# A change to a kernel

A Trainium2 kernel in Tile. Each change is traced through the code before it is run; then its result is given, and at the end why.

## The inputs

From the reference program:

~~~python
D_MODEL = 1024
BATCH = 1
SEQ = 128
DEPTH = 2
DEC_BATCH = 1
DEC_SEQ = 512
PAST_LEN = 128
GRID_W = 64
HEAD_DIM = 64
N_HEADS_A = 16
N_KV_A = 4
WINDOW = 128
BLOCK = 128
N_HEADS_B = 16
WIN_R = 8
WIN_C = 16
D_FF = 2816
CONV_W = 3
ROPE_BASE = 10000.0
EPS = 1e-6
SCALE = HEAD_DIM ** -0.5
N_A = (DEPTH + 1) // 2
N_B = DEPTH // 2
kernel_name = 'hybrid_prefix_diffusion_step'
_drawn_inputs = setup_inputs
def setup_inputs(seed: int = 0) -> dict:
    key = jax.random.key(seed)
    ks = jax.random.split(key, 26)
    f32 = jnp.float32
    def nrm(k, shape, scale):
        return jax.random.normal(k, shape, f32) * scale
    qkv_a = (N_HEADS_A + 2 * N_KV_A) * HEAD_DIM
    qkv_b = 3 * N_HEADS_B * HEAD_DIM
    return {
        'x_prompt': nrm(ks[0], (BATCH, SEQ, D_MODEL), 1.0),
        'x_sample': nrm(ks[1], (DEC_BATCH, DEC_SEQ, D_MODEL), 1.0),
        'cache_k_a': nrm(ks[2], (DEC_BATCH, N_A, PAST_LEN, N_KV_A, HEAD_DIM), 1.0),
        'cache_v_a': nrm(ks[3], (DEC_BATCH, N_A, PAST_LEN, N_KV_A, HEAD_DIM), 1.0),
        'cache_k_b': nrm(ks[4], (DEC_BATCH, N_B, PAST_LEN, N_HEADS_B, HEAD_DIM), 1.0),
        'cache_v_b': nrm(ks[5], (DEC_BATCH, N_B, PAST_LEN, N_HEADS_B, HEAD_DIM), 1.0),
        'c': nrm(ks[6], (DEC_BATCH, D_MODEL), 1.0),
        'c_ctx': nrm(ks[7], (D_MODEL,), 1.0),
        'norm_attn_w': 1.0 + nrm(ks[8], (DEPTH, D_MODEL), 0.05),
        'norm_ffn_w': 1.0 + nrm(ks[9], (DEPTH, D_MODEL), 0.05),
        'w_ada': nrm(ks[10], (DEPTH, D_MODEL, 6 * D_MODEL), D_MODEL ** -0.5),
        'b_ada': nrm(ks[11], (DEPTH, 6 * D_MODEL), 0.02),
        'w_qkv_a': nrm(ks[12], (N_A, D_MODEL, qkv_a), D_MODEL ** -0.5),
        'q_norm_a': 1.0 + nrm(ks[13], (N_A, HEAD_DIM), 0.05),
        'k_norm_a': 1.0 + nrm(ks[14], (N_A, HEAD_DIM), 0.05),
        'sink_a': nrm(ks[15], (N_A, N_HEADS_A), 0.5),
        'w_o_a': nrm(ks[16], (N_A, N_HEADS_A * HEAD_DIM, D_MODEL), (N_HEADS_A * HEAD_DIM) ** -0.5),
        'w_qkv_b': nrm(ks[17], (N_B, D_MODEL, qkv_b), D_MODEL ** -0.5),
        'q_norm_b': 1.0 + nrm(ks[18], (N_B, HEAD_DIM), 0.05),
        'k_norm_b': 1.0 + nrm(ks[19], (N_B, HEAD_DIM), 0.05),
        'rpb_b': nrm(ks[20], (N_B, N_HEADS_B, 2 * WIN_R - 1, 2 * WIN_C - 1), 0.5),
        'w_o_b': nrm(ks[21], (N_B, N_HEADS_B * HEAD_DIM, D_MODEL), (N_HEADS_B * HEAD_DIM) ** -0.5),
        'w_up': nrm(ks[22], (DEPTH, D_MODEL, 2 * D_FF), D_MODEL ** -0.5),
        'conv_w': nrm(ks[23], (DEPTH, CONV_W, 2 * D_FF), 0.5),
        'conv_b': nrm(ks[24], (DEPTH, 2 * D_FF), 0.02),
        'w_down': nrm(ks[25], (DEPTH, D_FF, D_MODEL), D_FF ** -0.5),
    }
def setup_inputs(seed=0):
    import zlib
    import numpy as np
    out = dict(_drawn_inputs(seed))
    spreads = {}
    factors = {'q_norm_a': 8.0, 'sink_a': 64.0, 'q_norm_b': 8.0, 'conv_b': 4.026}
    for name, (base, spread) in spreads.items():
        noise = np.random.default_rng([zlib.crc32(name.encode()), seed]).standard_normal(out[name].shape)
        drawn = base * np.exp(spread * noise) if base else spread * noise
        out[name] = __import__('jax').numpy.asarray(drawn.astype(out[name].dtype))
    for name, factor in factors.items():
        out[name] = (out[name] * factor).astype(out[name].dtype)
    return out
~~~

## The kernel

This version passes the check below. Parts that the changes do not touch are left out, as marked.

~~~python
from contextlib import ExitStack
from itertools import chain
import numpy as np
import concourse.bass as bass
import concourse.tile as tile
from concourse import bass_utils, mybir
from concourse.masks import make_identity
F32 = mybir.dt.float32
F32R = mybir.dt.float32r
AF = mybir.ActivationFunctionType
OP = mybir.AluOpType
AX = mybir.AxisListType
PSUM = bass.MemoryType.PSUM
DRAM = bass.MemoryType.DRAM
P = 128
D = 1024
NS = 512
T = 640
NT = 5
HD = 64
NF = 22
# ... lines 22 to 33 stand in the diff
B_LAG = 18
N_DVE = (3,)
# ... lines 36 to 42 stand in the diff
class Trunk:
# ... lines 44 to 50 stand in the diff
        if space is not None:
            kw["space"] = space
        if space is not DRAM:
            kw["reuse_waits"] = "tile"
# ... lines 55 to 57 left out
    def setup(self):
        nc, I = self.nc, self.I
        cp = self.cp = self.pool(self.top, "const")
        self.sm = self.pool(self.top, "small", bufs=4)
        self.ap = self.pool(self.top, "act", bufs=8)
# ... lines 63 to 70 stand in the diff
        self.identr = cp.tile([P, P], F32R, name="identr")
        nc.vector.tensor_copy(self.identr, self.ident)
        self.normw = cp.tile([P, 2, 2, 8], F32, name="normw")
        nc.sync.dma_start(self.normw, I["normw"])
        self.bcol = cp.tile([P, 2, 48], F32, name="bcol")
        nc.sync.dma_start(self.bcol, I["bcol"])
# ... lines 77 to 86 stand in the diff
        self.act_pin = ld
    def dep(self, ins, on):
        self.tc.add_manual_dep(
            ins.ins, on.ins.name,
            mybir.DependencyInfo(mybir.DependencyClass.NoSync, mybir.DependencyReason.DATA),
            reason="order")
    def dma(self, out, in_):
        i = self.nc.sync.dma_start(out, in_)
        if self.dma_chain:
            self.tc.keep_in_program_order(i)
        return i
    def mm(self, out, lhsT, rhs, start, stop):
        i = self.nc.tensor.matmul(out, lhsT, rhs, start=start, stop=stop)
        if self.chain:
            self.tc.keep_in_program_order(i)
        return i
    def tr(self, out, in_, idn):
        i = self.nc.tensor.transpose(out, in_, idn)
        if self.chain:
            self.tc.keep_in_program_order(i)
        return i
    def load_w(self, src, n, pool, lo_eng=None, stage=None, pin=False):
        nc = self.nc
        size = self.w_size
        if isinstance(pool, tuple):
            hi, lo = pool
        else:
            hi, lo = (pool.tile([P, size], F32R, name=nm, tag=nm, bufs=self.w_bufs)[:, 0:n] for nm in ("whi", "wlo"))
        if isinstance(stage, bass.AP):
            st = stage
        else:
            sp, tag, bufs = stage or (pool, "wst", self.wst_bufs)
            st = sp.tile([P, size], F32, name="wst", tag=tag, bufs=bufs)[:, 0:n]
        self.dma(st, src)
        i = nc.scalar.activation(hi, st, AF.Copy)
        if pin:
# ... lines 123 to 210 stand in the diff
        ss = self.sm.tile([P, 1], F32, name="nss", tag="nss")
        nc.scalar.activation(xn, x, AF.Square, accum_out=ss)
        nc.vector.tensor_scalar(xn, x, self.rsqrt(ss, 1, D), None, op0=OP.mult)
        for h in range(2):
            ps = self.psp.tile([P, 4, P], F32, name="ps_nt", tag="sp"[h], bufs=2)
            for c in range(4):
                self.tr(ps[:, c], xn[:, (4 * h + c) * P:(4 * h + c + 1) * P], self.ident)
            dst = xT[h][:, :, t * P:(t + 1) * P]
            if h == 0:
                nc.scalar.activation(dst, ps, AF.Copy)
            else:
                nc.vector.tensor_copy(dst, ps)
    def first_post(self, xT, hT, h, a, b, lo_eng, pin=False):
        nc = self.nc
        A = self.abA[(0, 0)]
        for lo, hi, j in ((a, min(b, NS), 0), (max(a, NS), b, 1)):
            if lo < hi:
                for c in range(4):
                    f = 4 * h + c
                    v = xT[h][:, c, lo:hi]
                    i = nc.vector.tensor_scalar(v, v, A[:, j, f:f + 1], self.mcol[0][:, j, f:f + 1], op0=OP.mult,
                                                op1=OP.add)
                    if pin:
                        self.tc.keep_in_program_order(i)
        v, d = xT[h][:, :, a:b], [hT[p][h][:, :, a:b] for p in range(2)]
        nc.scalar.activation(d[0], v, AF.Copy)
        lo_eng.tensor_tensor(d[1], v, _f(d[0]), OP.subtract)
    def ada_scale(self, l, s, a=0, b=8):
        if a == 0:
            self.abA[(l, s)] = self.cp.tile([P, 2, 8], F32, name=f"abA{l}{s}")
# ... lines 241 to 245 left out
        g = self.xp.tile([P, 2, D], F32, name=f"gate{l}{s}", tag="gate", bufs=1)
# ... lines 247 to 251 left out
        for _ in self.rsqrt_steps(ss, n, d, out):
# ... lines 253 to 280 left out
        nc.vector.tensor_scalar(xn, x, self.rsqrt(ss, 1, D), None, op0=OP.mult)
# ... lines 282 to 292 left out
    def norm_post(self, ps, xn, l, s, t, hT, perm=False, lo_eng=None):
# ... lines 294 to 296 left out
        A = self.abA[(l, s)]
# ... lines 298 to 314 left out
    def mm3(self, out, lh, ll, rh, rl, first, last):
        mm = self.mm
# ... lines 317 to 319 left out
    def qkv(self, hT, W, t, post, ps=None):
# ... lines 321 to 332 left out
    def load_group(self, name, g, W=None, t=None, pin=False, lo_eng=None):
        which = range(4) if t is None else {0: (0,), 1: (1,), 4: (2, 3)}[t]
# ... lines 335 to 358 left out
    def o_first(self, l, wo, of, xsrc, xdst):
# ... lines 360 to 362 left out
        W = self.load_o(wo, 0)
# ... lines 364 to 379 left out
    def x_update(self, ps, x, t, h, gate, pool_add=True):
# ... lines 381 to 386 left out
    def proj_part(self, hl, W, xs, t, gate):
        hi, lo = hl
        n = len(W)
        sl = slice(t * P, (t + 1) * P)
        for h in range(2):
            ps = self.psp.tile([P, 512], F32, name="ps_dn", tag="dn", bufs=2)
            cs = slice(h * 512, (h + 1) * 512)
            for k in range(n):
                self.mm3(ps, hi[:, k, sl], lo[:, k, sl], W[k][0][:, cs], W[k][1][:, cs], k == 0, k == n - 1)
            self.x_update(ps, xs[t], t, h, gate)
            yield h
    def a_setup(self, pin=False):
        nc, I, mp = self.nc, self.I, self.mp
# ... lines 400 to 410 left out
        wr = mp.tile([P, 2, 2, HD], F32, name="wrowA")
# ... lines 412 to 435 left out
        nc, mp = self.nc, self.mp
        st = {}
# ... lines 438 to 451 left out
        ps = self.psp.tile([P, 512], F32, name="ps_tr", tag="tr", bufs=1)
# ... lines 453 to 456 left out
    def a_place(self, st, t):
# ... lines 458 to 462 left out
        pt = self.psp.tile([P, 512], F32, name="ps_tr", tag="tr", bufs=1)
# ... lines 464 to 470 left out
        nc, mp = self.nc, self.mp
# ... lines 472 to 513 left out
    A_WIN = {0: (0, 3, 384, (0, 1, 5)), 1: (0, 4, 128, (0, 1, 5, 2)), 2: (128, 4, 128, (1, 5, 2, 3)),
             3: (256, 3, 0, (5, 2, 3)), 4: (640, 1, 0, (4,))}
    def a_score(self, st, g, b, sc):
        nc, mp = self.nc, self.mp
        k0, nb, m0, blocks = self.A_WIN[b]
# ... lines 519 to 551 left out
    def a_pv(self, st, g, b, sc, of):
        nc, mp = self.nc, self.mp
        k0, nb, m0, blocks = self.A_WIN[b]
# ... lines 555 to 559 left out
        for i in range(nb + lag):
# ... lines 561 to 565 left out
            if i < nb:
                pp = self.psp.tile([P, 512], F32, name="ps_p", tag="p", bufs=2)
                for h in range(4):
                    self.tr(pp[:, h * P:(h + 1) * P], sc[h][:, i * P:(i + 1) * P], self.ident)
                ph, pl = (x[:, self.ring % 5] for x in self.ptr)
                self.ring += 1
                nc.scalar.activation(ph, pp, AF.Copy)
                nc.vector.tensor_tensor(pl, pp, _f(ph), OP.subtract)
                pts.append((ph, pl))
            if i < nb + lag - 1:
                yield
# ... lines 577 to 579 left out
        nc.scalar.activation(dst, po3[0:64], AF.Copy)
        nc.vector.tensor_tensor(dst, dst, po3[64:128], OP.add)
        yield
    KU_B = {0: (1,), 1: (3,), 2: (5,), 3: (0, 6), 4: (8,), 5: (2, 4, 7)}
    def b_scratch(self, r):
# ... lines 585 to 588 left out
        if r < 8:
            self.dma(self.toep[:, r].rearrange("h (u k) -> h u k", k=8), self.I["rpbp"][:, :, 7 - r:15 - r])
        else:
            qc = r - 8
            self.dma(self.btab[qc * 8:qc * 8 + 8],
                              self.toep.rearrange("h r u -> r h u")[:, :, (15 - qc) * 8:(15 - qc) * 8 + 256])
    def b_setup(self):
        nc, I, mp = self.nc, self.I, self.mp
        self.qTr = self.ap.tile([P, 2, 2, T], F32R, name="qTr", tag="act")
        self.hsb = self.ap.tile([P, NT, 3, P], F32R, name="hsb", tag="act")
        self.ring = 0
        self.maskB = mp.tile([P, 3, 2, P], F32, name="maskB")
        nc.sync.dma_start(self.maskB, I["maskB"])
# ... lines 602 to 610 stand in the diff
        nc, mp, I = self.nc, self.mp, self.I
        st = {"h": [None, None], "n": 0}
        st["y"] = mp.tile([P, NT, 4, HD], F32, name="yb", tag="yb", bufs=2)
        st["v"] = mp.tile([P, 2, 6, P], F32R, name="vb", tag="vb", bufs=self.vb_bufs)
        st["kvc"] = kvc = mp.tile([P, 2, 2, HD], F32, name="kvc", tag="kvc", bufs=1)
        nc.sync.dma_start(kvc[:, 0], I["ckb"][:, 2 * G:2 * G + 2])
        nc.sync.dma_start(kvc[:, 1], I["cvb"][:, 2 * G:2 * G + 2])
        st["kc"] = kc = mp.tile([P, 2, 2, HD], F32R, name="kcb", tag="kcb", bufs=2)
        self.tc.keep_in_program_order(nc.scalar.activation(kc[:, :, 0], kvc[:, 0], AF.Copy))
        nc.gpsimd.tensor_tensor(kc[:, :, 1], kvc[:, 0], _f(kc[:, :, 0]), OP.subtract)
        self.split_v(st["v"][:, :, 5], kvc[:, 1], nc.gpsimd, pin=True)
        return st
    def b_post(self, st, G, t, ps):
# ... lines 624 to 631 stand in the diff
        if t == 4:
            vo = self.sm.tile([P, 2, HD], F32, name="kvo", tag="kvo", bufs=1)
            nc.scalar.activation(vo, ps[:, 256:384].rearrange("p (h d) -> p h d", d=HD), AF.Copy)
        ss = self.sm.tile([P, 8], F32, name="ssa", tag="ssa")
        nc.vector.tensor_reduce(out=ss[:, 0:4], in_=sq.rearrange("p (h d) -> p h d", d=HD), axis=AX.X, op=OP.add)
        r = self.rsqrt(ss[:, 0:4], 4, HD)
        (nc.vector if G < Y_DVE_GROUPS else nc.gpsimd).tensor_tensor(y, y, r[:, :, None].to_broadcast([P, 4, HD]), OP.mult)
# ... lines 639 to 641 left out
    def b_head(self, st, e):
        nc, mp = self.nc, self.mp
# ... lines 644 to 646 left out
        def split(a, b):
            assert st["n"] >= b
            n = b - a
            yq = y[:, a:b, e][:, :, None, :].to_broadcast([P, n, 2, HD])
            yk = y[:, a:b, 2 + e]
            q0, q1 = (hs[:, a:b, i].rearrange("p t (a d) -> p t a d", a=2) for i in range(2))
            nc.scalar.activation(q0, yq, AF.Copy)
            nc.scalar.activation(hs[:, a:b, 2, 0:HD], yk, AF.Copy)
# ... lines 655 to 660 left out
        hd["qT"], hd["kT"], hd["ready"], hd["blocks"] = qT, kT, False, 0
        hd["ph"] = mp.tile([P, 13, P], F32R, name="phb", tag="phb", bufs=self.ptb_bufs)
        hd["pl"] = mp.tile([P, 13, P], F32R, name="plb", tag="plb", bufs=self.ptb_bufs)
        yield
# ... lines 665 to 693 left out
    B_WIN = {0: (0, 0, (0, 1, 2)), 1: (1, 6, (0, 2, 1)), 2: (3, 6, (0, 2, 1)), 3: (5, 3, (0, 1, 2))}
    BV = ((0, 2, 1, 0), (6, 9, 2, 1), (3, 5, 1, 2))
    def b_bias(self, h, w):
# ... lines 697 to 700 left out
        b2 = self.base.rearrange("p (u k) -> p u k", u=2)
        self.nc.gpsimd.tensor_tensor(self.bv[:, a:z:step], self.maskB[:, m], b2, OP.subtract)
    def b_score(self, st, i):
        nc, mp = self.nc, self.mp
        assert st["ready"]
        qT, kT = st["qT"], st["kT"]
        ps = self.psp.tile([P, 512], F32, name="ps_s", tag="s", bufs=2)
        m = self.sm.tile([P, 1], F32, name="bm", tag="bm")
        l = self.sm.tile([P, 1], F32, name="bl", tag="bl")
        if i < 4:
            u0, b0, order = self.B_WIN[i]
            out, n = ps[:, 0:384], 384
            rhs = kT[:, u0:u0 + 3].rearrange("p u k -> p (u k)")
        else:
            out, n, order = ps[:, 0:256], 128, (0,)
# ... lines 716 to 745 left out
        st = sts[G]["h"][e]
# ... lines 747 to 754 left out
        for kb, out, sel in jobs:
# ... lines 756 to 773 left out
    def up(self, hT, W, out):
        ps = self.psp.tile([P, 1024], F32, name="ps_up", tag="up", bufs=3)
        out.append(ps[:, 192:832])
        w = 1024 if len(W) == 1 else 768
        for h in range(2):
            o = ps[:, 192 + h * 320:512 + h * 320]
            sl = slice(h * 320, (h + 1) * 320)
            for c in range(8):
# ... lines 782 to 784 left out
                mm = self.mm
# ... lines 786 to 789 left out
    def conv(self, u, f, pool):
# ... lines 791 to 794 left out
        for a, b in ((0, NS), (NS, T)):
            nc.vector.scalar_tensor_tensor(z[:, a + 1:b], u[:, a:b - 1], w[:, 0:1], z[:, a + 1:b], op0=OP.mult, op1=OP.add)
            nc.vector.scalar_tensor_tensor(z[:, a:b - 1], u[:, a + 1:b], w[:, 2:3], z[:, a:b - 1], op0=OP.mult, op1=OP.add)
        return z
    def ffn(self, l, hT, xs, groups, first, ahead, after):
        nc, fp = self.nc, self.fp
        gate = None
        f = 0
        for gi, n in enumerate(groups):
            gh = self.ap.tile([P, 4, T], F32R, name="gh", tag="act")
            gl = self.ap.tile([P, 4, T], F32R, name="gl", tag="act")
            for k in range(n):
                zz = []
                for ff in (f + k, f + k + NF):
                    if first:
                        u = first.pop(0)
                    else:
                        u = []
                        w = ahead.pop(0) if ahead else self.load_w(self.I["wup"][l, ff], 1024, self.wp)
                        for _ in self.up(hT, [w], u):
                            pass
                    zz.append(self.conv(u[0], ff, fp))
                    after("up")
                silu = nc.scalar.activation(zz[0], zz[0], AF.Silu)
                nc.vector.tensor_tensor(zz[0], zz[0], zz[1], OP.mult)
                nc.scalar.activation(gh[:, k], zz[0], AF.Copy)
                nc.gpsimd.tensor_tensor(gl[:, k], zz[0], _f(gh[:, k]), OP.subtract)
            last = gi == len(groups) - 1
            if last:
                self.pin_exp(silu)
            W = [self.load_w(self.I["wdown"][l, f + k], 1024, self.wp) for k in range(n)]
            f += n
            if gate is None:
                gate = self.load_gate(l, 1)
            if last:
# ... lines 830 to 840 stand in the diff
        k.setup()
        adactx = top.enter_context(ExitStack())
        k.adp = k.pool(adactx, "ada")
        xin = [I["x"][t * P:(t + 1) * P] for t in range(NT)]
        c2 = top.enter_context(ExitStack())
        k.wst_bufs, k.w_bufs, k.w_size = 2, 6, 768
# ... lines 847 to 853 stand in the diff
            sp = k.pool(c1, "start", side="right")
# ... lines 855 to 874 stand in the diff
                    k.first_post(xT, hT, 0, i * P, i * P + P, nc.gpsimd, pin=True)
                else:
# ... lines 877 to 883 stand in the diff
            k.mp = k.pool(c2, "mixa", side="right")
            k.qT_bufs, k.pexp_bufs = 3, 4
            k.a_setup(pin=True)
# ... lines 887 to 893 stand in the diff
            for n in range(21):
                g, t = n // 5, n % 5
                u = n - 4
                if t == 0 and 0 < g < 4:
                    sts.append(k.a_begin(g))
                if n == 19:
                    k.dma_chain = False
                if n in (4, 14):
                    ofs.append(k.ap.tile([P, 4, T], F32, name="of", tag="act"))
                gens = {"T": place, "S": iter(()), "V": iter(()), "Q": iter(()), "A": steps}
                if 0 <= u + 1 < 20:
                    scs[u + 1] = []
                    gens["S"] = k.a_score(sts[(u + 1) // 5], (u + 1) // 5, (u + 1) % 5, scs[u + 1])
                if u >= 0:
                    gens["V"] = k.a_pv(sts[u // 5], u // 5, u % 5, scs[u], ofs[u // 10])
                if g < 4:
                    place = iter(())
# ... lines 911 to 917 stand in the diff
                    gens["S"] = chain(gens["S"], *(k.a_score(st, 3, v - 15, scs[v]) for v in (18, 19)))
                    gens["V"] = chain(gens["V"], *(k.a_pv(st, 3, v - 15, scs[v], ofs[1]) for v in (17, 18, 19)))
                    gens["O"] = k.o_first(0, "woa", ofs[0], xin, k.xd[0])
                    run(gens, SLOTS["AT"])
# ... lines 922 to 924 left out
                if g < 3 and t in (0, 1, 4):
                    Wn = k.load_group("wqa", g + 1, Wn if t else None, t)
                if t == 4 and g < 3:
                    W = Wn
            k.chain = False
            for _ in steps:
                pass
# ... lines 932 to 935 left out
def mixer_b(nc, k, tc, top, hT, W):
        I = k.I
        with ExitStack() as c2:
            k.wst_bufs, k.w_bufs, k.w_size = 2, 6, 768
            cw = top.enter_context(ExitStack())
            k.wp = k.pool(cw, "wb")
            k.mp = k.pool(c2, "mixb", side="right")
            k.vb_bufs, k.ptb_bufs, k.peb_bufs = 3, 2, 3
            for i in range(len(W), 4):
                W.append(k.load_w(I["wqb"][0, i], 768, k.wp, nc.vector if LO_DVE_SLOTS else None))
# ... lines 946 to 948 left out
            if k.q_next is not None:
                k.st_next = k.b_begin(0)
                sts.append(k.st_next)
                for _ in k.q_next:
# ... lines 953 to 959 stand in the diff
            outs = iter(())
            scs = {}
            def score(u):
# ... lines 963 to 966 left out
                yield
            def pt(u):
                k.b_pt(sts[u // 10]["h"][u // 5 % 2], u % 5, *scs.pop(u))
                yield
            for s in range(41):
                G, t = s // 5, s % 5
                if t == 0 and len(sts) <= G < 8:
                    sts.append(k.b_begin(G))
# ... lines 975 to 977 left out
                if s in (9, 29):
                    ofs.append(k.ap.tile([P, 4, T], F32, name="of", tag="act"))
                base = 2 * s - B_LAG
                gens = {"H": heads, "Q": iter(())}
                gens["S"] = chain(*(score(u) for u in (base + 2, base + 3) if 0 <= u < 80))
                gens["P"] = chain(*(pt(u) for u in (base, base + 1) if 0 <= u < 80))
# ... lines 984 to 986 left out
                gens["V"] = outs
                if G < 8:
                    st = sts[G]
                    if s != 4 or k.q_next is None:
                        ps = k.psp.tile([P, 512], F32, name="ps_mm", tag=Q_TAGS[s], bufs=2) if s in Q_TAGS else None
                        gens["Q"] = k.qkv(hT, W, t, lambda ps: k.b_post(st, G, t, ps), ps)
                    run(gens, SLOTS[f"b{t}"] if s != 4 else "H", only="HV")
                else:
                    for n in (12, 13, 14, 15):
                        outs = chain(outs, k.b_out(n, sts, ofs[1]))
                    gens["S"] = chain(*(score(u) for u in range(base + 2, 80)))
                    gens["P"] = chain(*(pt(u) for u in range(base, 80)))
                    gens["V"] = outs
                    gens["O"] = k.o_first(1, "wob", ofs[0], k.xd[1], k.xd[2])
                    run(gens, SLOTS["BT"])
                if G < 7 and t in (0, 1, 4):
                    Wn = k.load_group("wqb", G + 1, Wn if t else None, t, s < W_PIN_SLOTS, nc.vector if s < LO_DVE_SLOTS else None)
                if t == 4:
                    W = Wn
            k.chain = False
        finish_layer(k, 1, "wob", ofs[1], k.xd[2], cw)
def run(gens, order, only=""):
    for c in order:
        next(gens[c], None)
    for c, g in gens.items():
# ... lines 1012 to 1020 stand in the diff
        k.xp = k.pool(c, f"x{l}", side="right")
        k.fp = k.pool(c, f"ffn{l}", side="right")
        if l == 1:
# ... lines 1024 to 1030 stand in the diff
            dv = pm.rearrange("p (h c r) -> p h c r", h=8, r=2)
            sv = k.ident.rearrange("p (r h c) -> p h c r", r=2, h=8)
            nc.vector.tensor_copy(dv[:, 0:7], sv[:, 1:8])
            nc.vector.tensor_copy(dv[:, 7], sv[:, 0])
        xs = []
        for t in range(NT):
            x = k.xp.tile([P, D], F32, name="x", tag="x", bufs=5)
            nc.sync.dma_start(x, xsrc[t])
            xs.append(x)
# ... lines 1040 to 1045 stand in the diff
        k.xn_bufs = 3
        xns = {}
        def norm(t, where):
            xn = xns.pop(t)
            k.norm_post(k.norm_tr(xn, t, dn=where == "d"), xn, l, 1, t, hT)
        def product(t, h):
            ps = k.psp.tile([P, 512], F32, name="ps_dn", tag="dn", bufs=2)
            for _ in k.o_product(ps, hl, W[h], t):
                pass
            k.x_update(ps, xs[t], t, h, k.gateo, pool_add=False)
            if h == 1:
                xns[t] = k.norm_stat(xs[t], k.fp)
# ... lines 1058 to 1060 left out
        for c_ in OPROJ.split():
# ... lines 1062 to 1064 left out
            elif c_[0] == "w":
                src = k.I["wup"][l, (0, NF, 1)[i]]
                stage = ust[:, 768 * i:768 * i + 768], (ust[:, 2304:2560] if i == 0 else None)
                ups.append(k.up(hT, [k.load_w(src[:, a:b], b - a, k.wp, None, s)
                                     for a, b, s in ((0, 768, stage[0]), (768, 1024, stage[1]))], first[i]))
            elif c_[0] == "u":
                next(ups[i])
            else:
                product(int(c_[0]), i)
        for u in ups:
            for _ in u:
                pass
        ust = k.ap.tile([P, 4 * T], F32, name="ust", tag="act")
        ahead = []
        for i in range(2):
            wx = k.ap.tile([P, 4 * T], F32R, name="wx", tag="act")
            ahead.append(k.load_w(k.I["wup"][l, (NF + 1, 2)[i]], 1024, (wx[:, 0:1024], wx[:, 1024:2048]), None,
                                  ust[:, 1024 * i:1024 * i + 1024]))
        cw.close()
        k.wst_bufs, k.w_bufs, k.w_size = 2, 5, 1024
# ... lines 1085 to 1099 stand in the diff
            for _ in steps:
                pass
            if l == 0:
                k.ada_scale(1, 0)
                k.ada_scale(1, 1)
                k.hT_next = k.new_hT("hB")
                wx = [k.ap.tile([P, 4 * T], F32R, name="wxb", tag="act") for _ in range(2)]
                at = [w[:, i * 768:(i + 1) * 768] for w in wx for i in range(3)]
                k.W_next = [k.load_w(k.I["wqb"][0, i], 768, tuple(at[2 * i:2 * i + 2]), None,
                                     k.adp.tile([P, 1024], F32, name="wxs", tag="adst", bufs=4)[:, 0:768])
# ... lines 1110 to 1112 left out
            def part(t, h, ks):
                sl, cs = slice(t * P, (t + 1) * P), slice(h * 512, (h + 1) * 512)
                for i in ks:
                    k.mm3(bank[t, h], g[0][:, i, sl], g[1][:, i, sl], W[i][0][:, cs], W[i][1][:, cs], i == 0, i == 3)
            def done(t, h):
                k.x_update(bank.pop((t, h)), xs[t], t, h, gate, pool_add=False)
                if l == 1:
                    sl = slice(h * 512, (h + 1) * 512)
                    o = k.O["out_1_dram"][0, t * P:(t + 1) * P, sl] if t < 4 else k.O["out_0_dram"][0, :, sl]
                    nc.sync.dma_start(o, xs[t][:, sl])
                elif h == 1:
                    nc.sync.dma_start(k.xd[1][t], xs[t])
                    xns[t] = k.norm_stat(xs[t], k.fp)
            def norm_b(t):
                xn = xns.pop(t)
                k.norm_post(k.norm_tr(xn, t, True), xn, 1, 0, t, k.hT_next, True, nc.vector if t in N_DVE else None)
            def q_next(n):
                if k.q_next is None:
                    k.q_next = k.qkv(k.hT_next, k.W_next, 4, lambda ps: k.b_post(k.st_next, 0, 4, ps),
                                     k.psp.tile([P, 512], F32, name="ps_mm", tag="dn", bufs=2))
                for _ in range(n):
                    next(k.q_next)
            up = k.psp.tile([P, 2, 512], F32, name="ps_dn", tag="up", bufs=3)
            for w in LAST.split():
                if w[0] in "nq":
                    if l == 0:
                        (norm_b if w[0] == "n" else q_next)(int(w[1]))
                    continue
                t, h = int(w[0]), int(w[1])
                if (t, h) not in bank:
                    bank[t, h] = up[:, h] if t == 4 else k.psp.tile([P, 512], F32, name="ps_dn", tag="dn", bufs=2)
                part(t, h, {"a": range(3), "b": (3,), "": range(4)}[w[2:]])
                if w[2:] != "a":
                    done(t, h)
            k.chain = False
# ... lines 1148 to 1156 stand in the diff
    f = np.float32
# ... lines 1158 to 1163 stand in the diff
    o["wada"] = a["w_ada"].reshape(2, 4, 2, P, 12, 512).transpose(0, 4, 1, 3, 2, 5)
    w = a["w_qkv_a"][0]
    w = np.concatenate([w[:, :1024].reshape(D, 4, 256), w[:, 1024:1280].reshape(D, 4, 64),
                        w[:, 1280:].reshape(D, 4, 64)], -1)
    o["wqa"] = w.reshape(4, 2, P, 4, 384).transpose(3, 0, 2, 1, 4).reshape(4, 4, P, 768)
    w = a["w_qkv_b"][0].reshape(D, 3, 8, 128).transpose(0, 2, 1, 3).reshape(D, 8, 384)
    o["wqb"] = w.reshape(4, 2, P, 8, 384).transpose(3, 0, 2, 1, 4).reshape(8, 4, P, 768)
    wo = a["w_o_a"][0].reshape(2, 2, 4, HD, D).transpose(0, 2, 1, 3, 4), a["w_o_b"][0]
    for n, w in zip(("woa", "wob"), wo):
        o[n] = w.reshape(2, 4, P, 2, 512).transpose(0, 3, 2, 1, 4).reshape(2, 2, P, 2048)
    o["wup"] = a["w_up"].reshape(2, 8, P, 44, P).transpose(0, 3, 2, 1, 4).reshape(2, 44, P, D)
    o["wdown"] = a["w_down"].reshape(2, NF, P, D)
    o["conv"] = np.concatenate([a["conv_w"], a["conv_b"][:, None]], 1).reshape(2, 4, 44, P).transpose(0, 3, 2, 1)
    sw = np.arange(HD).reshape(2, 2, 16)[:, ::-1].reshape(HD)
    o["wrowA"] = np.stack([np.stack([v, v[sw]]) for v in (a["q_norm_a"][0], a["k_norm_a"][0])])
    o["wrowB"] = np.stack([a["q_norm_b"][0], a["k_norm_b"][0]])
# ... lines 1180 to 1184 left out
    o["rpbp"] = np.pad(a["rpb_b"][0].transpose(0, 2, 1), ((0, 0), (8, 8), (0, 0)))
    t = np.arange(NS)
    fr = (f(10000.0) ** (-np.arange(16, dtype=f) / f(16))).astype(f)
    ar, ac = ((pos.astype(f)[:, None] * fr).astype(f) for pos in (t // 64, t % 64))
    cos = np.concatenate([np.cos(ar), np.cos(ar), np.cos(ac), np.cos(ac)], 1)
    sin = np.concatenate([-np.sin(ar), np.sin(ar), -np.sin(ac), np.sin(ac)], 1)
    o["rope"] = np.stack([cos, sin]).astype(f).reshape(2, 4, P, HD).transpose(2, 0, 1, 3)
    q, kk = np.arange(P)[:, None], np.arange(P)[None, :]
    z = np.zeros((P, P), f)
    pv = np.where(kk >= q, f(0), f(-NEG))
    nx = np.where(kk <= q, f(0), f(-NEG))
    o["maskA"] = np.concatenate([z, pv, z, z, nx, z], 1)
    qc = (np.arange(P) // 8)[:, None]
    kc = (np.arange(256) // 8)[None, :] - 8
# ... lines 1199 to 1205 left out
def kernel(**inputs):
    import concourse.bacc as _bacc
    nc = _bacc.Bacc("TRN2", target_bir_lowering=False, num_devices=1)
    arrays, I, O = {}, {}, {}
    for name, a in layout(inputs).items():
        arrays[f"in_{name}_dram"] = a
        I[name] = nc.dram_tensor(f"in_{name}_dram", a.shape, mybir.dt.from_np(a.dtype), kind="ExternalInput").ap()
    for i, shape in enumerate(_OUTS):
        n = f"out_{i}_dram"
        O[n] = nc.dram_tensor(n, shape, F32, kind="ExternalOutput").ap()
# ... lines 1216 to 1219 left out
~~~

## The check

Each version is built for the chip and then run in the instruction-level simulator with its race detector on. The run must end, and the outputs must be finite and agree with the reference within bounds. A version can fail by a data race, a semaphore race, a deadlock, NaN or inf, wrong values, a read of memory that it has not written, or a refusal by the build. The simulator fills memory that was never written with NaN and refuses most reads of bytes that still belong to an earlier tile. Tile gives a tile its slot at its first write; tiles of one tag take their slots in the order in which the code first writes them, while other ready work may be reordered; a deadlock over slots is found when the kernel is built. The race detector takes semaphore waits and drains, with what follows from them, as order. Queue order serves between TensorE's matmuls and transposes, except in the row-tile case below; on another engine it does not order a compute instruction's write after an earlier compute instruction's read, whatever the distance. It also counts as data races, when nothing orders them, two engines on one PSUM bank and 32-partition quadrant, reads included; two matmuls from different row tiles of one tiling mode into one bank and quadrant; and two Pool instructions in which different Q7 cores both read or both write the same 16 partitions, the cores being counted from each operand's start partition. A wait on an engine's compute instruction covers its earlier compute instructions. Most reads of SBUF or PSUM bytes last written under another tensor's name are refused, padding included.

## Change 1, to the kernel above

~~~diff
--- before.py
+++ after.py
@@ -22,12 +22,15 @@
 EPS = 1e-6
 NEG = -1.0e30
 TU = 47
-SLOTS = {"A0": "QQQQQQQQATT", "A1": "QQAQAQQAQQTQT", "A2": "QQAQAQQAQQTQT", "A3": "QSQASQQQSQQQTTSAA", "AT": "SSVOOVVSVOSOOTVVOOSOVSTVVOSVSOOOVVSOVSOVVSSOVOOVOVOOOV",
-       "a0": "VSQQSQVVSASVVTQQVTQQQQ", "a1": "QSSVVQQAVSVSQQQQVTQVQT", "a2": "SQVQQSVSAVSQQVVTQQQTVQ",
-       "a3": "QQVSSQQAVVVSVVSQQQQTTQ", "a4": "SSQQQVVSSVQQQAVVQTVQTQ",
-       "b0": "SVQQSQHPPVQQQQVQ", "b1": "VQHPSQQSHPQQVQQHV", "b2": "QHVQSPSQHQVQVQHPQ",
-       "b3": "HHSQVSQHPQQQVQVHQP", "b4": "SHPQQVSVQQHQQVQPH", "BT": "OSPOPSSVOOSOPVVSSOHHPOHPVOOHPOPOHVOOHOOPHSOSVHHSVVPOHOSVHPSHPOOHPOHSSOPVSVSPOVSPOOOVPPOOPVVVOOV"}
-START = "p p x0 p x1 d p n0 x2 n1 p p x3 d n2 p p x4 n3 p n4 s f0 p d w0 p w1 f1 f4 q d f2 f3 p w2 w3 d p"
+SLOTS = {"A0": "QQQQQQQQTT", "A1": "QQQQQQQTQT", "A2": "QQQQQQQTQT", "A3": "QSQSQQQSQQQTTS",
+         "AT": "SSVOOVVSVOSOOTVVOOSOVSTVVOSVSOOOVVSOVSOVVSSOVOOVOVOOOV",
+         "a0": "VSQQSQVVSSVVTQQVTQQQQ", "a1": "QSSVVQQVSVSQQQQVTQVQT", "a2": "SQVQQSVSVSQQVVTQQQTVQ",
+         "a3": "QQVSSQQVVVSVVSQQQQTTQ", "a4": "SSQQQVVSSVQQQVVQTVQTQ",
+         "b0": "SVQQSQHPPVQQQQVQ", "b1": "VQHPSQQSHPQQVQQHV", "b2": "QHVQSPSQHQVQVQHPQ",
+         "b3": "HHSQVSQHPQQQVQVHQP", "b4": "SHPQQVSVQQHQQVQPH",
+         "BT": "OSPOPSSVOOSOPVVSSOHHPOHPVOOHPOPOHVOOHOOPHSOSVHHSVVPOHOSVHPSHPOOHPOHSSOPVSVSPOVSPOOOVPPOOPVVVOOV"}
+ADA_SLOTS, ADA_PLACES = (1, 3, 5, 8, 11, 14), (4, 10)
+START = "p p x0 p p x1 p p n0 x2 n1 p p x3 n2 p x4 n3 n4 p s f0 w0 w1 p p f1 f4 p f2 p p f3 q p w2 w3 p"
 LO_DVE_SLOTS = 2
 Y_DVE_GROUPS = 1
 Q_TAGS = {1: "p", 3: "p"}
@@ -36,7 +39,7 @@
 W_PIN_SLOTS = 1
 O_DVE = (), (0, 2)
 LAST = "40a 41a 00a 01a 40b 41b 00b 01b 10 11 n4 20 n0 21 30 n1 31 n2 q6 n3"
-ADA_STEPS = [1, 1, 1, 2, 1, 1, 1, 1]
+ADA_UPS = (0, 1, 3, 4, 6, 7, 8, 9, 11, 12, 14, 15, 17, 18, 20, 21, 23, 24, 26, 27, 29, 30, 32, 33), (0, 1, 3, 4)
 OPROJ = "00 10 20 01 11 21 n0 30 n1 40 w0 n2 31 41 w1 u0 n3d w2 u1 n4d u2 u0 u1 u2"
 def _f(ap):
     return ap.bitcast(F32)
@@ -44,7 +47,7 @@
     def __init__(self, nc, tc, I, O, ctx):
         self.nc, self.tc, self.I, self.O = nc, tc, I, O
         self.top = ctx
-        self.act_pin = self.q_next = None
+        self.act_pin = self.q_next = self.ada_next = None
         self.chain = self.dma_chain = False
     def pool(self, ctx, name, bufs=1, space=None, side=None):
         kw = dict(name=name, bufs=bufs)
@@ -63,8 +66,9 @@
         self.dp = self.pool(self.top, "dram", space=DRAM)
         craw = cp.tile([P, 8, 2], F32, name="craw")
         nc.sync.dma_start(craw, I["c2"])
-        self.cT = cp.tile([P, 8, 2], F32, name="cT")
-        silu = nc.scalar.activation(self.cT, craw, AF.Silu)
+        self.cT = cp.tile([P, 8, 32], F32, name="cT")
+        nc.vector.memset(self.cT, 0.0)
+        silu = nc.scalar.activation(self.cT[:, :, 0:2], craw, AF.Silu)
         self.pin_exp(silu)
         self.ident = cp.tile([P, P], F32, name="ident")
         make_identity(nc, self.ident)
@@ -77,10 +81,8 @@
         self.mcol = [cp.tile([P, 2, 48], F32, name=f"mcol{l}") for l in range(2)]
         self.abA = {}
         self.gd = self.dp.tile([2, 2, 2, D], F32, name="gd")
-        self.e01 = e = cp.tile([P, 2, 2], F32, name="e01")
-        nc.vector.memset(e, 0.0)
-        for j in range(2):
-            nc.vector.memset(e[:, j, j:j + 1], 1.0)
+        self.sel = cp.tile([P, 2], F32, name="sel")
+        nc.sync.dma_start(self.sel, I["sel"])
     def pin_exp(self, after):
         ld = self.nc.scalar.preload_act_table_set("natural_log_exp_and_others")
         self.dep(ld, after)
@@ -123,88 +125,63 @@
             self.tc.keep_in_program_order(i)
         (lo_eng or nc.gpsimd).tensor_tensor(lo, st, _f(hi), OP.subtract)
         return hi, lo
-    def ada_dve(self, l, n):
-        nc, ad = self.nc, self.adp
-        acc = ad.tile([P, 2, 512], F32, name="adacc", tag="adst", bufs=4)
-        for i in range(4):
-            st = self.ada_tile(ad, l, n, i)
-            for k in range(2):
-                kc = 2 * i + k
-                for j in range(2):
-                    col = self.cT[:, kc, j:j + 1]
-                    if kc == 0:
-                        ins = nc.vector.tensor_scalar(acc[:, j], st[:, k], col, None, op0=OP.mult)
-                    else:
-                        ins = nc.vector.scalar_tensor_tensor(acc[:, j], st[:, k], col, acc[:, j], op0=OP.mult, op1=OP.add)
-                    self.tc.keep_in_program_order(ins)
-            yield
-        ps = self.ps1("ps_ada")
-        if (n // 2) % 3 == 2:
-            for j in range(2):
-                self.mm(ps[0:2], self.e01[:, j], acc[:, j], start=(j == 0), stop=(j == 1))
-            row = ad.tile([2, 512], F32, name="adrow", tag="adrow", bufs=1)
-            nc.vector.tensor_copy(row, ps[0:2])
-            self.ada_done(l, n, row)
-        else:
-            for m in range(4):
-                for j in range(2):
-                    self.mm(ps[:, 2 * m + j:2 * m + j + 1], acc[:, j, m * P:(m + 1) * P], self.e01[:, 0, 0:1], True, True)
-            self.ada_cols(l, n, ps)
+    def ada_tiles(self, l, n):
+        return [self.ada_tile(self.adp, l, n, i) for i in range(4)]
     def ada_tile(self, pool, l, n, i, tag="adst", bufs=4):
         st = pool.tile([P, 2, 512], F32, name="adst", tag=tag, bufs=bufs)
         self.dma(st, self.I["wada"][l, n, i])
         return st
-    def ada_ahead(self, l, blocks, ahead):
-        q = []
-        for n in blocks:
+    def ada_sums(self, ps, tiles, which):
+        for q in range(2):
+            for i in which:
+                self.mm(ps[32 * i:32 * i + 32], self.cT[:, 2 * i + q], tiles[i][:, q], start=(q == 0), stop=(q == 1))
+    def ada_row(self, l, n, ps, on_act):
+        row = self.adp.tile([P, 512], F32, name="adrow", tag="adrow", bufs=1)
+        if (n // 2) % 3 == 2:
+            self.dma(row[98:99], self.I["b_ada"][l, n * 512:n * 512 + 512].partition_broadcast(1))
+        if on_act:
+            self.nc.scalar.activation(row[0:98], ps[0:98], AF.Copy)
+        else:
+            self.nc.vector.tensor_copy(row[0:98], ps[0:98])
+        return row
+    def ada_queue(self, blocks, on_act, tag, bufs):
+        tiles = self.ada_next or self.ada_tiles(*blocks[0])
+        self.ada_next = None
+        for i, (l, n) in enumerate(blocks):
+            ps = self.psp.tile([P, 512], F32, name="ps_ada", tag=tag, bufs=bufs)
+            self.ada_sums(ps, tiles, range(4))
+            row = self.ada_row(l, n, ps, on_act)
+            if i + 1 < len(blocks):
+                tiles = self.ada_tiles(*blocks[i + 1])
+            yield
+            self.ada_done(l, n, row, ps)
+            yield
+    def ada_first(self, pool, order):
+        for n, tag in order:
+            ps = self.psp.tile([P, 512], F32, name="ps_row", tag=tag, bufs=2 if tag == "mm" else 1)
+            tiles = []
             for i in range(4):
-                q.append(self.ada_tile(self.adp, l, n, i))
-                if len(q) > ahead:
-                    yield q.pop(0)
-        yield from q
-    def ada_pe(self, l, n):
-        nc, ad = self.nc, self.adp
-        row = ad.tile([2, 512], F32, name="adrow", tag="adrow", bufs=1)
-        for i in range(4):
-            w = next(self.ada_in)
-            ps = self.ps1("ps_ada")
-            for q in range(2):
-                self.mm(ps[0:2], self.cT[:, 2 * i + q], w[:, q], start=(q == 0), stop=(q == 1))
-            if i == 0:
-                nc.vector.tensor_copy(row, ps[0:2])
-            else:
-                nc.vector.tensor_tensor(row, ps[0:2], row, OP.add)
-            yield
-        self.ada_done(l, n, row)
-        yield
-    def ada_done(self, l, n, row):
+                tiles.append(self.ada_tile(pool, 0, n, i, "load", 12))
+                if i % 2:
+                    self.ada_sums(ps, tiles, (i - 1, i))
+                if i == 3:
+                    row = self.ada_row(0, n, ps, True)
+                yield
+            self.ada_done(0, n, row, ps)
+    def ada_done(self, l, n, row, ps):
         nc = self.nc
         if (n // 2) % 3 == 2:
-            br = self.adp.tile([2, 512], F32, name="brow", tag="brow", bufs=1)
-            nc.sync.dma_start(br, self.I["b_ada"][l, n * 512:n * 512 + 512].partition_broadcast(2))
-            nc.vector.tensor_tensor(br, row, br, OP.add)
-            nc.sync.dma_start(self.gd[l, n // 6, :, (n % 2) * 512:(n % 2) * 512 + 512], br)
+            self.mm(ps[0:2], self.sel[0:99], row[0:99], True, True)
+            nc.vector.tensor_copy(row[0:2], ps[0:2])
+            self.dma(self.gd[l, n // 6, :, (n % 2) * 512:(n % 2) * 512 + 512], row[0:2])
         else:
-            pt = self.ps1("ps_ada")
             for m in range(4):
-                self.tr(pt[:, 2 * m:2 * m + 2], row[:, m * P:(m + 1) * P], self.ident[0:2, 0:2])
-            self.ada_cols(l, n, pt)
+                self.mm(ps[:, 2 * m:2 * m + 2], row[0:98, m * P:(m + 1) * P], self.sel[0:98], True, True)
+            self.ada_cols(l, n, ps)
     def ada_cols(self, l, n, ps):
         self.nc.vector.tensor_tensor(self.mcol[l][:, :, 4 * n:4 * n + 4],
                                      ps[:, 0:8].rearrange("p (m j) -> p j m", j=2),
                                      self.bcol[:, l, 4 * n:4 * n + 4][:, None, :].to_broadcast([P, 2, 4]), OP.add)
-    def ada_first(self, pool, order):
-        for n in order:
-            ps = self.psp.tile([P, 512], F32, name="ps_row", tag="mm", bufs=2)
-            for i in range(4):
-                w = self.ada_tile(pool, 0, n, i, "load", 13)
-                for q in range(2):
-                    self.mm(ps[0:2], self.cT[:, 2 * i + q], w[:, q], start=(i == 0 and q == 0), stop=(i == 3 and q == 1))
-                if i == 3:
-                    row = self.adp.tile([2, 512], F32, name="adrow", tag="adrow", bufs=1)
-                    self.nc.vector.tensor_copy(row, ps[0:2])
-                yield
-            self.ada_done(0, n, row)
     def first_pre(self, x, t, xT, pool):
         nc = self.nc
         xn = pool.tile([P, D], F32, name="xn", tag="xn", bufs=2)
@@ -602,9 +579,7 @@
         wr = mp.tile([P, 2, HD], F32, name="wrowB")
         nc.sync.dma_start(wr, I["wrowB"].partition_broadcast(P))
         nc.vector.tensor_scalar(wr[:, 0], wr[:, 0], -HD ** -0.5, None, op0=OP.mult)
-        self.wB = mp.tile([P, 2, 2, HD], F32, name="wB")
-        for i in range(2):
-            nc.vector.tensor_copy(self.wB[:, i], wr[:, i][:, None, :].to_broadcast([P, 2, HD]))
+        self.wB = wr
         self.bv = mp.tile([P, 9, P], F32, name="bv")
         nc.gpsimd.memset(self.bv, 0.0)
     def b_begin(self, G):
@@ -624,8 +599,9 @@
         nc, mp = self.nc, self.mp
         st["n"] += 1
         y = st["y"][:, t]
-        nc.vector.tensor_tensor(y, ps[:, 0:256].rearrange("p (h d) -> p h d", d=HD),
-                                self.wB.rearrange("p a b d -> p (a b) d"), OP.mult)
+        nc.vector.tensor_tensor(y.rearrange("p (a b) d -> p a b d", a=2),
+                                ps[:, 0:256].rearrange("p (a b d) -> p a b d", a=2, d=HD),
+                                self.wB[:, :, None, :].to_broadcast([P, 2, 2, HD]), OP.mult)
         sq = ps[:, 0:256]
         nc.scalar.activation(sq, sq, AF.Square)
         self.split_v(st["v"][:, :, t], ps[:, 256:384].rearrange("p (h d) -> p h d", d=HD))
@@ -830,11 +806,8 @@
                 after("last", (gh, gl), W, gate)
                 continue
             for t in range(NT):
-                for h in self.proj_part((gh, gl), W, xs, t, gate):
-                    if t == 2 and h == 0:
-                        after("up")
-    def ps1(self, name):
-        return self.psp.tile([P, 512], F32, name=name, tag=self.tag1, bufs=self.tag1_bufs)
+                for _ in self.proj_part((gh, gl), W, xs, t, gate):
+                    pass
 def body(nc, tc, I, O):
     with ExitStack() as top:
         k = Trunk(nc, tc, I, O, top)
@@ -847,7 +820,6 @@
         cw = top.enter_context(ExitStack())
         k.wp = k.pool(cw, "wa")
         k.psp = k.pool(c2, "psa", space=PSUM)
-        k.tag1, k.tag1_bufs = "tr", 1
         k.chain = k.dma_chain = True
         hT = k.new_hT("hA")
         with ExitStack() as c1:
@@ -855,20 +827,18 @@
             xT = [k.ap.tile([P, 4, T], F32, name=f"xT{h}", tag="act") for h in range(2)]
             xt, W, sts = [], [], []
             q0 = k.qkv(hT, W, 0, lambda ps: k.a_post(sts[0], 0, 0, ps))
-            rows, sums = k.ada_first(sp, (0, 2, 1)), k.ada_dve(0, 3)
+            rows = k.ada_first(sp, ((0, "mm"), (2, "mm"), (1, "o"), (3, "tr")))
             for w in START.split():
                 i = int(w[1:] or 0)
                 if w[0] == "p":
                     next(rows, None)
-                elif w[0] == "d":
-                    next(sums, None)
                 elif w[0] == "x":
-                    xt.append(sp.tile([P, D], F32, name="x0", tag="load", bufs=13))
+                    xt.append(sp.tile([P, D], F32, name="x0", tag="load", bufs=12))
                     k.dma(xt[-1], xin[i])
                 elif w[0] == "n":
                     k.first_pre(xt[i], i, xT, sp)
                 elif w[0] == "w":
-                    W.append(k.load_w(I["wqa"][0, i], 768, k.wp, None, (sp, "load", 13)))
+                    W.append(k.load_w(I["wqa"][0, i], 768, k.wp, None, (sp, "load", 12)))
                 elif w[0] == "s":
                     k.ada_scale(0, 0, 0, 4)
                 elif w[0] == "f":
@@ -877,7 +847,7 @@
                     for _ in range(4):
                         next(q0)
             k.ada_scale(0, 0, 4, 8)
-            k.ada_in = k.ada_ahead(0, range(4, 10), 2)
+            k.ada_next = k.ada_tiles(0, 4)
             k.first_post(xT, hT, 1, 0, P, nc.vector)
             k.first_post(xT, hT, 1, P, 2 * P, nc.gpsimd, pin=True)
         with c2:
@@ -887,7 +857,7 @@
             k.first_post(xT, hT, 1, 2 * P, NS, nc.gpsimd, pin=True)
             k.first_post(xT, hT, 1, NS, T, nc.gpsimd, pin=True)
             sts.append(k.a_begin(0))
-            steps = ada_queue(k, 0, range(4, 10), k.ada_pe)
+            steps = k.ada_queue([(0, n) for n in range(4, 10)], True, "mm", 2)
             ofs, scs = [], {}
             k.xd = [k.dp.tile([NT, P, D], F32, name=f"xd{i}") for i in range(3)]
             place = iter(())
@@ -911,7 +881,11 @@
                     st = sts[g]
                     gens["Q"] = k.qkv(hT, W, t, lambda ps: k.a_post(st, g, t, ps)) if n else q0
                     place = k.a_place(st, t)
-                    run(gens, SLOTS[f"A{n}" if n < 4 else f"a{t}"])
+                    order = SLOTS[f"A{n}" if n < 4 else f"a{t}"]
+                    if n in ADA_SLOTS:
+                        a, b = ADA_PLACES
+                        order = order[:a] + "A" + order[a:b] + "A" + order[b:]
+                    run(gens, order)
                 else:
                     for v in (18, 19):
                         scs[v] = []
@@ -953,7 +927,6 @@
                     pass
                 k.psf.close()
             k.psp = k.pool(c2, "psb", space=PSUM)
-            k.tag1, k.tag1_bufs = "tr", 1
             for w in range(3):
                 k.b_bias(0, w)
             heads = iter(())
@@ -1012,9 +985,6 @@
         if c not in only and c != "A":
             for _ in g:
                 pass
-def ada_queue(k, l, blocks, how):
-    for n in blocks:
-        yield from how(l, n)
 def finish_layer(k, l, wo, of, xsrc, cw):
     nc = k.nc
     with ExitStack() as c:
@@ -1024,7 +994,6 @@
             k.adp = k.pool(c, "ada2", side="right")
         k.psf = ExitStack()
         k.psp = k.pool(k.psf, f"psf{l}", space=PSUM)
-        k.tag1, k.tag1_bufs = "dn", 2
         k.z_bufs = 4
         if l == 0:
             pm = k.perm = k.cp.tile([P, P], F32, name="perm")
@@ -1040,6 +1009,7 @@
         hl = k.split_oT(of, l == 0)
         W = k.load_o(wo, 1)
         hT = k.new_hT(f"hF{l}")
+        k.ada_next = k.ada_tiles(l, 10)
         k.convc = k.fp.tile([P, 44, 4], F32, name="convc")
         nc.sync.dma_start(k.convc, k.I["conv"][l])
         k.chain = True
@@ -1085,15 +1055,13 @@
         k.wp = k.pool(c, f"wf{l}")
         first = list(first)
         k.chain = False
-        if l == 0:
-            steps = ada_queue_l0(k)
-        else:
-            steps = ada_queue(k, 1, range(10, 12), k.ada_dve)
-        SK = list(ADA_STEPS)
+        blocks = [(l, 10), (l, 11)] + [(1, n) for n in range(10) if l == 0]
+        steps = k.ada_queue(blocks, False, "dn", 2)
+        ups_done = iter(range(44))
         def after(kind, *args):
             if kind == "up":
-                for _ in range(SK.pop(0) if SK else 1):
-                    next(steps, None)
+                if next(ups_done) in ADA_UPS[l]:
+                    next(steps)
             else:
                 last(*args)
         def last(g, W, gate):
@@ -1148,9 +1116,6 @@
         k.ffn(l, hT, xs, (4, 4, 2, 4, 4, 4), first, ahead, after)
         if l == 1:
             k.psf.close()
-def ada_queue_l0(k):
-    yield from ada_queue(k, 0, range(10, 12), k.ada_dve)
-    yield from ada_queue(k, 1, range(0, 10), k.ada_dve)
 _OUTS = [(1, 128, 1024), (1, 512, 1024), (1, 1, 128, 4, 64), (1, 1, 128, 4, 64), (1, 1, 128, 16, 64), (1, 1, 128, 16, 64)]
 def layout(i):
     a = {k: np.asarray(v) for k, v in i.items()}
@@ -1158,6 +1123,7 @@
     o = {}
     o["x"] = np.concatenate([a["x_sample"][0], a["x_prompt"][0]], 0)
     o["c2"] = np.stack([a["c"][0], a["c_ctx"]], -1).reshape(8, P, 2).transpose(1, 0, 2)
+    o["sel"] = np.stack([(np.arange(P) % 32 == j) | (np.arange(P) == 98) for j in range(2)], 1)
     o["normw"] = np.stack([a["norm_attn_w"], a["norm_ffn_w"]], 1).reshape(2, 2, 8, P).transpose(3, 0, 1, 2)
     o["bcol"] = a["b_ada"].reshape(2, 48, P).transpose(2, 0, 1)
     o["b_ada"] = a["b_ada"]
~~~

### Trace

1. Hunks in order.
- Slot strings lose "A". ADA_SLOTS, ADA_PLACES and a new START appear. ADA_STEPS becomes ADA_UPS.
- `ada_next` is added. `cT` grows to [P,8,32], zeroed. `e01` is replaced by `sel` [P,2], loaded by DMA.
- The ada code is rewritten: `ada_sums` (four 32-column products in one bank), `ada_row` (tag adrow, 98 partitions plus bias at 98), `ada_queue`, `ada_first` (tags mm, o, tr), and `ada_done` through `sel`.
- `wB` is now `wr` [P,2,HD], broadcast in `b_post`.
- `ps1` and `tag1` are gone. Tag load has 12 bufs. Mixer A takes "mm" and the FFN takes "dn" for ps_ada.
- `ada_next` is loaded in `body` and in `finish_layer`. `after` follows ADA_UPS. `layout` gains `o["sel"]`.

2. Operands of `ada_sums`: `self.mm(ps[32 * i:32 * i + 32], self.cT[:, 2 * i + q], tiles[i][:, q], start=(q == 0), ...)`. The stationary operand is [128,32], the moving one [128,512], and the output [32,512] is one 2 KiB bank. i=0..3 starts at partitions 0, 32, 64, 96, all legal column tiles. Does a start for i=1 destroy the open group of i=0, since the loop opens all four before q=1? The Trainium skill's PSUM page gives the zero region as bank by written quadrant, and each group fills exactly one quadrant, so the four groups are independent. K is 128 throughout, so there is a single row tile and the row-tile race does not arise.

3. Is anything in ps unwritten when `ps[0:98]` is read? Each output covers its whole quadrant, so rows 0..127 are written. Rows 32i+2..32i+31 are products with zeros: `nc.vector.memset(self.cT, 0.0)` comes before the Silu into `[:, :, 0:2]`, and the overlap makes Tile order the two. No NaN enters.

4. Sum through `sel`. Column j is true at p%32==j and at p==98. Over 0:98 it picks j, 32+j, 64+j, 96+j; the last is 97 for j=1, inside the range. 98%32=2 is picked only by the second term, so `sel[0:99]` adds the bias once to both columns. Shapes: lhsT [99,2] and rhs [99,512] give [2,512]; lhsT `row[0:98, m*P:...]` [98,128] and rhs [98,2] give [128,2]. K chunks: wada splits D as (4,2,P) and c2 as (8,P), so 2i+q matches.

5. Bytes at row partition 98: `self.dma(row[98:99], ...partition_broadcast(1))` writes them when `(n//2)%3==2`, and `ada_done` reads them under the same condition. For other n only 0:98 is read. A DMA may start at 98, and the ACT or DVE copy starts at 0. The copy `row[0:2]` from `ps[0:2]` follows the matmul reading row and precedes the DMA to `gd`; all are overlaps on named tiles.

6. Row reuse: adrow has one buffer. For n=4 then n=5, the DMA to `gd` reads row 4, then the bias DMA is the first write of row 5 and the ACT copy the second write. Could the ACT copy overtake that read? Tile generates the semaphores for slot reuse, and `reuse_waits="tile"` is set on the pool; its handling of a second writer is not printed. The printed lines show no manual bypass, so no race can be claimed.

7. `sel` itself: the expression in `layout` is boolean, the tile is F32, and `nc.sync.dma_start(self.sel, I["sel"])` is HWDGE, on which a cast is not allowed. `I["sel"]` takes `mybir.dt.from_np(a.dtype)`. Whether the return of `layout` converts to f32 is in left-out lines 1199 to 1205. This stays open and carries some risk.

8. START has 17 p. Four blocks yield 16 times and the 17th call runs `ada_done` for block 3. `s` comes after p10; block 2 (columns 8..11) finished at p9 and block 0 at p5, so `ada_scale(0,0,0,4)` and f0 have their inputs. Block 1 finishes at p13. `ada_scale(0,0,4,8)` and the h=1 posts come after p17. All closed.

9. Load slots, 12: p1 p2 x0 p3 p4 x1 p5 p6 x2 p7 p8 x3 fill them. p9, x4 and p10 each need any slot that an earlier tile has freed, such as that of p1 or p2, whose sums were issued at p2, or x0's, read at n0. w0, w1 and p11 onwards likewise need slots of tiles whose readers come earlier in the program. No chained DMA waits for a later matmul.

10. PSUM in A: mm 2, s 2, p 2, tr 1, plus "o". Blocks 0 and 2 take mm; q0 takes the third mm tile, long after block 0 finished at p5. Block 3 in tr ends at p17, before `a_begin(0)`. The "o" allocation in `a_pv` is left out; with one bank the total is 8. Its declaration cannot be checked.

11. Mixer A queue: six blocks at two yields is 12. ADA_SLOTS has six entries with two A each, and `run` does not drain A. At n=1, `order[:4]+"A"+order[4:10]+"A"` on a string of 10 keeps both. A middle trip, n=8: "QQVS" opens the Q bank, A opens the ada bank, and the second A is in the same string, so at most two mm tiles live. At n=14 block 9 ends. The tiles for block i+1 are requested after block i's sums, so adst 4 suffices.

12. FFN queue, layer 0: 12 blocks need 24 calls, and ADA_UPS[0] has 24 entries. Layer 1: four calls for two blocks. `ups_done` has 44 and there are 22*2 ups. Is an ada bank in dn held across a projection using both dn banks? Group ends are at ups 7, 15, 19, 27, 35, 43; pairs (6,7), (14,15), (17,18), (26,27) all close before them. Blocks 10 and 11 end by up 4, before `load_gate(l, 1)`. `k.chain` is False here, yet tile dependencies hold the products, the copy and the second products in order.

13. `b_post`: old wB[a,b,d] was wr[a,d], so `self.wB[:, :, None, :]` broadcast equals it; y splits (a b) the same way. That is three free dimensions on VectorE, one PSUM input. The `-HD ** -0.5` scaling still precedes it on the named tile.

14. Space: const gains about 960 bytes for cT, adrow keeps 2 KiB, brow's 2 KiB goes, load loses 4 KiB, and mixb loses the 1 KiB wB. No pool phase visibly grows beyond padding. `tag1`, `ps1`, `ada_in` and `e01` have no printed reader left.

15. Weighing: no certain fault is found. The riskiest new access is the copy of `ps[0:98]` over four interleaved groups, closed by full-quadrant outputs and by quadrant-wide zero regions. Left uncertain are the dtype of `sel` (a build refusal if not converted), the "o" tag, and the two-writer row. The forecast is a pass.

Verdict before the run: it passes the check (chance of passing: 77 in 100).

### Result

The version passed the check.

## Why change 1 passed

A near version read memory that it had not written, or went out of bounds:

~~~text
RuntimeError: Attempt to read data for sbuf tensor mcol0_83 (id: 12) accessed memory that's uninitialized
~~~

From that version to this one:

~~~diff
--- before.py
+++ after.py
@@ -31,5 +31,5 @@
          "BT": "OSPOPSSVOOSOPVVSSOHHPOHPVOOHPOPOHVOOHOOPHSOSVHHSVVPOHOSVHPSHPOOHPOHSSOPVSVSPOVSPOOOVPPOOPVVVOOV"}
 ADA_SLOTS, ADA_PLACES = (1, 3, 5, 8, 11, 14), (4, 10)
-START = "p p x0 p p x1 p p n0 x2 n1 p p x3 n2 p x4 n3 n4 p s f0 w0 w1 p p f1 f4 p f2 f3 q p w2 w3 p p"
+START = "p p x0 p p x1 p p n0 x2 n1 p p x3 n2 p x4 n3 n4 p s f0 w0 w1 p p f1 f4 p f2 p p f3 q p w2 w3 p"
 LO_DVE_SLOTS = 2
 Y_DVE_GROUPS = 1
~~~

The easiest place to break is the count of `p` tokens in START. `ada_first` yields 16 times, four tiles for each of blocks 0, 2, 1 and 3, and each block's `self.ada_done(0, n, row, ps)` stands after its fourth yield. It therefore runs on calls 5, 9, 13 and 17. START drives the generator through `next(rows, None)`, and nothing drains `rows` afterwards. The passing string has 17 `p`, the last one after `w3`, so block 3 reaches `ada_cols` and writes columns 12 to 15 of `mcol[0]` before `k.ada_scale(0, 0, 4, 8)`.

The near version has only 16 `p`: `f2 f3 q p w2 w3 p p` follows the thirteenth, where this version has `f2 p p f3 q p w2 w3 p`. Block 3's sums and row are made there, but its `ada_done` never runs. The message names mcol0. The reader is likely the scale step for h=1, whose body is only partly printed. Blocks 0, 2 and 1 complete in both versions.

The deciding rule comes from the code: a generator's code after its last yield needs one more `next`. That unwritten memory is refused is the checker's stated rule, which the message confirms.

On a chip. No chip run of this version is shown, and a pass in the simulator leaves that open.

The trace in hindsight. The forecast was right. Step 8 decided it: 17 `p` against 16 yields, with the 17th call running `ada_done` for block 3 ahead of `ada_scale(0,0,4,8)`. Recounting the START tokens, the 12 load slots, the 24 entries of `ADA_UPS[0]` and the group ends gives the same numbers. 

Step 7 (dtype of `sel`) and step 10 (the "o" tag) rested on left-out lines. The result settles both for the build. Step 6 relied on Tile ordering the two writers of a reused row; the detector reported nothing there.

To carry over. When a token string drives a generator whose final work follows its last yield, count the tokens against yields plus one, and check that the extra call comes before the first reader of what that work writes.
